# A change to a kernel

A Trainium2 kernel in Tile for eight cores. Each change is traced through the code before it is run; then its result is given, and at the end why.

## The inputs

From the reference program:

~~~python
D_MODEL = 1024
BATCH = 1
SEQ = 1024
DEPTH = 1
CHUNK = 64
N_LEFT_CHUNKS = 8
LEFT = N_LEFT_CHUNKS * CHUNK
BAND = (N_LEFT_CHUNKS + 1) * CHUNK
ATTN_HEADS = 8
HEAD_DIM = 64
D_ATTN = ATTN_HEADS * HEAD_DIM
MAX_REL = 256
N_REL = 2 * MAX_REL + 1
D_CONV = D_MODEL - D_ATTN
CONV_WIDTH = 31
N_BRANCHES = 2
D_IN = 2 * D_CONV + 3 * D_ATTN + N_BRANCHES * D_MODEL
N_EXPERTS = 16
N_GROUPS = 4
EXPERTS_PER_GROUP = N_EXPERTS // N_GROUPS
TOP_K = 2
D_FF_EXPERT = 512
ALPHA = (2.0 * DEPTH) ** 0.25
BETA = (8.0 * DEPTH) ** -0.25
LN_EPS = 1e-5
kernel_name = "hybrid_conv_chunkattn_grouped_moe_deepnorm"
_drawn_inputs = setup_float32
def setup_float32(seed: int = 0) -> dict:
    key = jax.random.key(0)
    ks = jax.random.split(key, 24)
    L, D = DEPTH, D_MODEL
    nrm = lambda k, shape, s: jax.random.normal(k, shape, jnp.float32) * s
    return {
        "x": nrm(ks[0], (BATCH, SEQ, D), 1.0),
        "w_in": nrm(ks[1], (L, D, D_IN), D ** -0.5),
        "b_in": nrm(ks[2], (L, D_IN), 0.02),
        "w_dw": nrm(ks[3], (L, CONV_WIDTH, D_CONV), CONV_WIDTH ** -0.5),
        "b_dw": nrm(ks[4], (L, D_CONV), 0.02),
        "ln_conv_g": 1.0 + nrm(ks[5], (L, D_CONV), 0.02),
        "ln_conv_b": nrm(ks[6], (L, D_CONV), 0.02),
        "w_conv_out": nrm(ks[7], (L, D_CONV, D), D_CONV ** -0.5),
        "rel_bias": nrm(ks[8], (L, ATTN_HEADS, N_REL), 0.1),
        "w_attn_out": nrm(ks[9], (L, D_ATTN, D), D_ATTN ** -0.5),
        "w_o": nrm(ks[10], (L, D, D), BETA * D ** -0.5),
        "b_o": nrm(ks[11], (L, D), 0.02),
        "ln1_g": 1.0 + nrm(ks[12], (L, D), 0.02),
        "ln1_b": nrm(ks[13], (L, D), 0.02),
        "w_router": nrm(ks[14], (D, N_EXPERTS), D ** -0.5),
        "b_router": nrm(ks[15], (N_EXPERTS,), 0.01),
        "w_gate_up": nrm(ks[16], (L, N_EXPERTS, D, 2 * D_FF_EXPERT), D ** -0.5),
        "w_down": nrm(ks[17], (L, N_EXPERTS, D_FF_EXPERT, D), BETA * D_FF_EXPERT ** -0.5),
        "ln2_g": 1.0 + nrm(ks[18], (L, D), 0.02),
        "ln2_b": nrm(ks[19], (L, D), 0.02),
    }
def setup_float32(seed=0):
    import zlib
    import numpy as np
    out = dict(_drawn_inputs(seed))
    spreads = {}
    factors = {'b_in': 3.246,
     'b_dw': 3.32,
     'ln_conv_g': 4.58,
     'ln_conv_b': 8.0,
     'rel_bias': 5.346,
     'ln2_g': 8.47,
     'ln2_b': 8.262,
     'b_router': 3.111}
    for name, (base, spread) in spreads.items():
        noise = np.random.default_rng([zlib.crc32(name.encode()), seed]).standard_normal(out[name].shape)
        drawn = base * np.exp(spread * noise) if base else spread * noise
        out[name] = __import__('jax').numpy.asarray(drawn.astype(out[name].dtype))
    for name, factor in factors.items():
        out[name] = (out[name] * factor).astype(out[name].dtype)
    return out
def setup_inputs():
    return {k: jnp.asarray(v).astype(jnp.bfloat16) for k, v in setup_float32(0).items()}
~~~

## The kernel

This version passes the check below. Lines that stand in the diff are not repeated here, as marked.

~~~python
import numpy as np
import concourse.bass as bass
import concourse.tile as tile
# ... lines 4 to 9 stand in the diff
ALPHA = 2.0 ** 0.25
# ... lines 11 to 16 stand in the diff
    }
def kernel(tc, ins, outs):
    nc = tc.nc
    out = outs[0]
    pid = nc.sync.partition_id()
    gpid = nc.gpsimd.partition_id()
    x = ins["x"][0]
    w_in = ins["w_in"][0]
    b_in = ins["b_in"][0]
    from contextlib import ExitStack
    with ExitStack() as ctx:
        cst = ctx.enter_context(tc.sbuf_pool(name="cst", bufs=1))
        ps = ctx.enter_context(tc.psum_pool(name="ps", bufs=3))
        ps1 = ctx.enter_context(tc.psum_pool(name="ps1", bufs=2))
        wk = ctx.enter_context(tc.sbuf_pool(name="wk", bufs=2))
        def big(name="big", dt=F32):
            return ps.tile([128, 1024], F32, tag="big", name=name)
        ident = cst.tile([128, 128], BF, name="ident")
        anti = cst.tile([128, 128], BF, name="anti")
        identf = cst.tile([128, 128], F32, name="identf")
        ones = cst.tile([128, 128], BF, name="ones")
        nc.vector.memset(ones[:], 1.0)
        mhalf = cst.tile([128, 1], F32, name="mhalf")
        nc.vector.memset(mhalf[:], -0.5)
        nc.gpsimd.affine_select(out=ident[:], in_=ones[:], pattern=[[-1, 128]], compare_op=ALU.is_equal,
                                fill=0.0, base=0, channel_multiplier=1)
# ... lines 43 to 51 stand in the diff
            nc.sync.dma_start(out=wA[:, :, i * 64:(i + 1) * 64], in_=wv[:, :, bass.ds(pid * 64 + base, 64)])
        for t in range(0, 8, 2):
            nc.sync.dma_start(out=xsb[:, t:t + 2, :], in_=xv[:, t:t + 2, :])
        for i, base in enumerate((2560, 3584)):
            nc.sync.dma_start(out=wGt[:, :, i * 128:(i + 1) * 128], in_=wv[:, :, bass.ds(pid * 128 + base, 128)])
        bias16 = cst.tile([128, 5], BF, name="bias16")
        bias = cst.tile([128, 5], F32, name="bias")
        bcol = lambda base, n, mul: b_in[bass.ds(gpid * mul + base, n)].rearrange("(p o) -> p o", o=1)
        nc.gpsimd.dma_start(out=bias16[0:64, 0:1], in_=bcol(0, 64, 64))
        nc.gpsimd.dma_start(out=bias16[64:128, 0:1], in_=bcol(512, 64, 64))
        nc.gpsimd.dma_start(out=bias16[0:64, 1:2], in_=bcol(1024, 64, 64))
        nc.gpsimd.dma_start(out=bias16[64:128, 1:2], in_=bcol(1536, 64, 64))
        nc.gpsimd.dma_start(out=bias16[:, 2:3], in_=bcol(2560, 128, 128))
        nc.gpsimd.dma_start(out=bias16[:, 3:4], in_=bcol(3584, 128, 128))
        bdw = ins["b_dw"][0][bass.ds(gpid * 64, 64)].rearrange("(p o) -> p o", o=1)
        nc.gpsimd.dma_start(out=bias16[0:64, 4:5], in_=bdw)
        nc.gpsimd.dma_start(out=bias16[64:128, 4:5], in_=bdw)
        nc.vector.tensor_copy(bias[:], bias16[:])
        nc.vector.tensor_scalar_mul(bias[0:64, 1:2], bias[0:64, 1:2], 0.125)
        bv = cst.tile([128, 64], BF, name="bv")
        nc.gpsimd.dma_start(out=bv[:], in_=b_in[bass.ds(gpid * 64 + 2048, 64)].partition_broadcast(128))
        rb = cst.tile([1, 513], BF, name="rb")
        rvs = cst.tile([1, 768], BF, name="rvs")
        nc.gpsimd.dma_start(out=rb[:], in_=ins["rel_bias"][0][bass.ds(gpid, 1), :])
        nc.vector.tensor_copy(rvs[:, 0:383], rb[:, 512:513].to_broadcast([1, 383]))
        nc.vector.tensor_copy(rvs[:, 383:768], rb[:, 512:127:-1])
        rvd = nc.dram_tensor("rvd", [1, 768], BF)
        nc.sync.dma_start(out=rvd[:, :], in_=rvs[:])
        Bt = cst.tile([128, 640], BF, name="Bt")
        bsrc = bass.AP(rvd, 0, [[1, 128], [1, 640]])
        nc.sync.dma_start(out=Bt[:], in_=bsrc)
        nc.vector.memset(Bt[0:64, 0:64], NEG)
        nc.vector.memset(Bt[64:128, 576:640], NEG)
        wd2 = cst.tile([31, 128], BF, name="wd2")
        for j in range(2):
            nc.gpsimd.dma_start(out=wd2[:, j * 64:(j + 1) * 64], in_=ins["w_dw"][0][:, bass.ds(gpid * 64, 64)])
        wps = ps1.tile([128, 32], BF, tag="sm", name="wps")
        nc.tensor.transpose(wps[:, 0:31], wd2[:], ident[0:31, 0:31])
        wcol = cst.tile([128, 16, 2], BF, name="wcol")
        nc.vector.memset(wcol[:], 0.0)
        nc.vector.tensor_copy(wcol[0:64, :, 0], wps[0:64, 0:31:2])
        nc.vector.tensor_copy(wcol[0:64, 1:16, 1], wps[0:64, 1:30:2])
        nc.vector.tensor_copy(wcol[64:128, 0:15, 0], wps[64:128, 1:30:2])
        nc.vector.tensor_copy(wcol[64:128, :, 1], wps[64:128, 0:31:2])
        id2 = cst.tile([128, 64], BF, name="id2")
        nc.vector.tensor_copy(id2[0:64, :], ident[0:64, 0:64])
        nc.vector.tensor_copy(id2[64:128, :], ident[64:128, 64:128])
        dg = cst.tile([128, 32, 64], BF, name="dg", tag="D1")
        nc.vector.tensor_tensor(out=dg[:], in0=id2[:].unsqueeze(1).to_broadcast([128, 32, 64]),
                                in1=wcol[:].rearrange("p a b -> p (a b)").unsqueeze(2).to_broadcast([128, 32, 64]),
                                op=ALU.mult)
        wca = cst.tile([128, 8, 1024], BF, name="wca", tag="WC")
        wco = wca[:, 0:4, :]
        wao = wca[:, 4:8, :]
        wo = cst.tile([128, 8, 1024], BF, name="wo", tag="W")
        nc.sync.dma_start(out=wco, in_=ins["w_conv_out"][0].rearrange("(k p) d -> p k d", p=128))
        nc.sync.dma_start(out=wao, in_=ins["w_attn_out"][0].rearrange("(k p) d -> p k d", p=128))
        nc.sync.dma_start(out=wo[:], in_=ins["w_o"][0].rearrange("(k p) d -> p k d", p=128))
        lcg = cst.tile([128, 512], BF, name="lcg")
        lcb = cst.tile([128, 512], BF, name="lcb")
        nc.sync.dma_start(out=lcg[:], in_=ins["ln_conv_g"][0].partition_broadcast(128))
        nc.sync.dma_start(out=lcb[:], in_=ins["ln_conv_b"][0].partition_broadcast(128))
        vecs = {}
        for n in ("b_o", "ln1_g", "ln1_b", "ln2_g", "ln2_b"):
            vecs[n] = cst.tile([128, 1024], BF, name="v_" + n)
            nc.sync.dma_start(out=vecs[n][:], in_=ins[n][0].partition_broadcast(128))
        wr = cst.tile([128, 8, 16], BF, name="wr")
        wrf = cst.tile([128, 8, 16], F32, name="wrf")
        nc.sync.dma_start(out=wr[:], in_=ins["w_router"][:, :].rearrange("(k p) e -> p k e", p=128))
        nc.vector.tensor_copy(wrf[:], wr[:])
        br = cst.tile([128, 16], BF, name="br")
# ... lines 123 to 138 stand in the diff
            for k in range(8):
                nc.tensor.transpose(tp[:, k, :], xsb[:, t, k * 128:(k + 1) * 128], ident[:])
            eng = nc.vector.tensor_copy if t % 2 else nc.scalar.copy
            eng(xT[:, :, t * 128:(t + 1) * 128], tp[:])
        def proj(dst, w):
            for h in range(2):
                for k in range(8):
                    nc.tensor.matmul(dst[:, h * 512:(h + 1) * 512], lhsT=w[:, k, :], rhs=xT[:, k, h * 512:(h + 1) * 512],
                                     start=k == 0, stop=k == 7)
        pag = big("pag")
# ... lines 149 to 155 stand in the diff
                                           scalar=bias[0:64, 0:1], in1=sg[:, j:1024:2], op0=ALU.add, op1=ALU.mult)
        pqk = big("pqk")
        proj(pqk, wA[:, :, 128:256])
        qT = cst.tile([64, 1024], BF, name="qT")
        kT = cst.tile([64, 1024], BF, name="kT")
        nc.scalar.activation(qT[:], pqk[0:64, :], ACTF.Identity, bias=bias[0:64, 1:2], scale=0.125)
        nc.vector.tensor_scalar_add(kT[:], pqk[64:128, :], bias[64:128, 1:2])
        vt = cst.tile([128, 8, 64], BF, name="vt")
        pv = ps1.tile([128, 8, 64], F32, tag="sm", name="pv")
        for t in range(8):
            for k in range(8):
                nc.tensor.matmul(pv[:, t, :], lhsT=xT[:, k, t * 128:(t + 1) * 128], rhs=wA[:, k, 256:320],
                                 start=k == 0, stop=k == 7)
        nc.vector.tensor_tensor(out=vt[:], in0=pv[:], in1=bv[:].unsqueeze(1).to_broadcast([128, 8, 64]), op=ALU.add)
        pc = ps1.tile([128, 512], F32, tag="sm", name="pc")
# ... lines 171 to 181 stand in the diff
                if rep:
                    inc = cc.remote_dma_broadcast_einops(dst, src, remote_sem=rs, repeat=pat)
                else:
# ... lines 185 to 201 stand in the diff
                nc.vector.bn_stats(st[:, i, :], s)
            mv = wk.tile([128, 2], F32, name="mv")
            nc.vector.bn_aggr(mv[:], st[:].rearrange("p a b -> p (a b)"))
            rstd = wk.tile([128, 1], F32, name="rstd")
            nc.vector.tensor_scalar_add(rstd[:], mv[:, 1:2], EPS)
# ... lines 207 to 229 stand in the diff
        for p in range(8):
            k0 = max(0, p - 4)
            nk = p - k0 + 1
            j0 = (k0 - (p - 4)) * 128
            W = nk * 128
            s = big("s")
            for c0 in range(0, W, 512):
                c1 = min(W, c0 + 512)
                nc.tensor.matmul(s[:, c0:c1], lhsT=qT[:, p * 128:(p + 1) * 128], rhs=kT[:, k0 * 128 + c0:k0 * 128 + c1],
                                 start=True, stop=False)
                nc.tensor.matmul(s[:, c0:c1], lhsT=anti[:], rhs=Bt[:, j0 + c0:j0 + c1], start=False, stop=True)
            nmx = wk.tile([128, 1], F32, name="nmx")
            nc.vector.tensor_reduce(out=nmx[:], in_=s[:, 0:W], axis=AX.X, op=ALU.max, negate=True)
            pe = wk.tile([128, 640], BF, name="pe")
            sm = wk.tile([128, 1], F32, name="sm")
            nc.scalar.activation(pe[:, 0:W], s[:, 0:W], ACTF.Exp, bias=nmx[:], accum_out=sm[:])
            nc.vector.reciprocal(sm[:], sm[:])
            nc.vector.tensor_scalar_mul(pe[:, 0:W], pe[:, 0:W], sm[:])
            pt = ps.tile([128, 5, 128], BF, tag="big", name="pt")
            for i in range(nk):
                nc.tensor.transpose(pt[:, i, :], pe[:, i * 128:(i + 1) * 128], ident[:])
            pts = wk.tile([128, 5, 128], BF, name="pts")
            nc.vector.tensor_copy(pts[:, 0:nk, :], pt[:, 0:nk, :])
            po = ps1.tile([64, 128], F32, tag="sm", name="po")
            for i in range(nk):
                nc.tensor.matmul(po[:], lhsT=vt[:, k0 + i, :], rhs=pts[:, i, :], start=i == 0, stop=i == nk - 1)
            nc.scalar.copy(asend[:, p, :], po[:])
        arecv = cst.tile([64, 8, 128], BF, name="arecv")
        a2a(arecv[:], asend[:])
        aT = cst.tile([128, 4, 128], BF, name="aT")
        nc.vector.tensor_copy(aT[0:64, :, :], arecv[:, 0:8:2, :])
        nc.vector.tensor_copy(aT[64:128, :, :], arecv[:, 1:8:2, :])
        pya = big("pya")
        for d in range(8):
            for k in range(4):
                nc.tensor.matmul(pya[:, d * 128:(d + 1) * 128], lhsT=wao[:, k, d * 128:(d + 1) * 128], rhs=aT[:, k, :],
                                 start=k == 0, stop=k == 3)
        mtmp = wk.tile([128, 8, 128], F32, name="mtmp", tag="T4", bufs=1)
        nc.vector.tensor_tensor(out=mtmp[:], in0=pya[:].rearrange("p (d t) -> p d t", d=8), in1=grecv[:, :, 1, :], op=ALU.mult)
        nc.vector.tensor_tensor(out=mix[:], in0=mtmp[:], in1=mixc[:], op=ALU.add)
        pmo = big("pmo")
        for h in range(2):
            for k in range(8):
                nc.tensor.matmul(pmo[:, h * 512:(h + 1) * 512], lhsT=mix[:, k, :], rhs=wo[:, k, h * 512:(h + 1) * 512],
                                 start=k == 0, stop=k == 7)
        xb = cst.tile([128, 1024], F32, name="xb", tag="M2")
        nc.vector.scalar_tensor_tensor(out=xb[:], in0=xo[:], scalar=ALPHA, in1=vecs["b_o"][:], op0=ALU.mult, op1=ALU.add)
# ... lines 277 to 293 stand in the diff
        lg = wk.tile([128, 16], F32, name="lg")
        nc.vector.tensor_tensor(out=lg[:], in0=plg[:], in1=br[:], op=ALU.add)
        nm = wk.tile([128, 1], F32, name="nm")
        nc.vector.tensor_reduce(out=nm[:], in_=lg[:], axis=AX.X, op=ALU.max, negate=True)
        ee = wk.tile([128, 16], F32, name="ee")
        nc.scalar.activation(ee[:], lg[:], ACTF.Exp, bias=nm[:])
        e4 = ee[:].rearrange("p (g a b) -> p g a b", g=4, a=2)
        mx = wk.tile([128, 4, 2], F32, name="mx")
        mn = wk.tile([128, 4, 2], F32, name="mn")
        nc.vector.tensor_tensor(out=mx[:], in0=e4[:, :, :, 0], in1=e4[:, :, :, 1], op=ALU.max)
        nc.vector.tensor_tensor(out=mn[:], in0=e4[:, :, :, 0], in1=e4[:, :, :, 1], op=ALU.min)
        m1 = wk.tile([128, 4], F32, name="m1")
        m2 = wk.tile([128, 4], F32, name="m2")
        nc.vector.tensor_tensor(out=m1[:], in0=mx[:, :, 0], in1=mx[:, :, 1], op=ALU.max)
        nc.vector.tensor_tensor(out=m2[:], in0=mx[:, :, 0], in1=mx[:, :, 1], op=ALU.min)
        nc.vector.tensor_tensor(out=mn[:, :, 0], in0=mn[:, :, 0], in1=mn[:, :, 1], op=ALU.max)
        nc.vector.tensor_tensor(out=m2[:], in0=m2[:], in1=mn[:, :, 0], op=ALU.max)
        gs = wk.tile([128, 8], F32, name="gs")
        nc.vector.memset(gs[:], -1.0)
        nc.vector.tensor_tensor(out=gs[:, 0:4], in0=m1[:], in1=m2[:], op=ALU.add)
        g8 = wk.tile([128, 8], F32, name="g8")
        gi = wk.tile([128, 8], mybir.dt.uint32, name="gi")
        nc.vector.max(g8[:], gs[:])
        nc.vector.max_index(gi[:], g8[:], gs[:])
        gif = wk.tile([128, 1], F32, name="gif")
        nc.vector.tensor_copy(gif[:], gi[:, 0:1])
        io4 = cst.tile([128, 4], F32, name="io4")
        nc.gpsimd.iota(io4[:], pattern=[[1, 4]], base=0, channel_multiplier=0, allow_small_or_imprecise_dtypes=True)
        gm = wk.tile([128, 4], F32, name="gm")
        nc.vector.tensor_scalar(out=gm[:], in0=io4[:], scalar1=gif[:], scalar2=None, op0=ALU.is_equal)
        rs = wk.tile([128, 1], F32, name="rs")
        nc.vector.reciprocal(rs[:], g8[:, 0:1])
        sel = wk.tile([128, 4, 4], F32, name="sel")
        ev = ee[:].rearrange("p (g a) -> p g a", g=4)
# ... lines 328 to 385 stand in the diff
~~~

## The check

Each version is built for the chip and then run in the instruction-level simulator with its race detector on. The run must end, and the outputs must be finite and agree with the reference within bounds. A version can fail by a data race, a semaphore race, a deadlock, NaN or inf, wrong values, a read of memory that it has not written, or a refusal by the build. The simulator fills memory that was never written with NaN and refuses most reads of bytes that still belong to an earlier tile. Tile gives a tile its slot at its first write; tiles of one tag take their slots in the order in which the code first writes them, while other ready work may be reordered; a deadlock over slots is found when the kernel is built.

## Change 1, to the kernel above

~~~diff
--- before.py
+++ after.py
@@ -4,6 +4,8 @@
 from concourse import mybir
 BF = mybir.dt.bfloat16
 F32 = mybir.dt.float32
+F16 = mybir.dt.float16
+I32 = mybir.dt.int32
 ACTF = mybir.ActivationFunctionType
 ALU = mybir.AluOpType
 AX = mybir.AxisListType
@@ -11,6 +13,7 @@
 EPS = 1e-5
 NEG = -1e30
 GROUPS = [list(range(8))]
+NB = 11
 def input_shard_spec():
     return {
         "w_down": (None, None, ("core_a", "core_b", "hbm"), None),
@@ -43,9 +46,11 @@
         nc.gpsimd.affine_select(out=anti[:], in_=ones[:], pattern=[[1, 128]], compare_op=ALU.is_equal,
                                 fill=0.0, base=-127, channel_multiplier=1)
         nc.vector.tensor_copy(identf[:], ident[:])
+        identh = cst.tile([128, 128], F16, name="identh")
+        nc.vector.tensor_copy(identh[:], ident[:])
         xsb = cst.tile([128, 8, 1024], BF, name="xsb", tag="A")
         xv = x.rearrange("(t p) d -> p t d", p=128)
-        wA = cst.tile([128, 8, 320], BF, name="wA")
+        wA = cst.tile([128, 8, 320], BF, name="wA", tag="wA")
         wGt = cst.tile([128, 8, 256], BF, name="wGt", tag="G1")
         wv = w_in.rearrange("(k p) c -> p k c", p=128)
         for i, base in enumerate((0, 512, 1024, 1536, 2048)):
@@ -123,16 +128,48 @@
         nc.sync.dma_start(out=br[:], in_=ins["b_router"][:].partition_broadcast(128))
         xo = cst.tile([128, 1024], BF, name="xo")
         nc.sync.dma_start(out=xo[:], in_=x[bass.ds(pid * 128, 128), :])
-        wgu = cst.tile([128, 8, 8, 2, 2, 64], BF, name="wgu")
+        wgu = cst.tile([128, 4, 8, 4, 128], BF, name="wgu")
         wgv = ins["w_gate_up"][0]
         for e in range(16):
             for h in range(2):
-                nc.sync.dma_start(out=wgu[:, e // 2, :, h, e % 2, :],
+                nc.sync.dma_start(out=wgu[:, e // 4, :, (e % 4) // 2 * 2 + h, (e % 2) * 64:(e % 2) * 64 + 64],
                                   in_=wgv[e].rearrange("(k p) c -> p k c", p=128)[:, :, bass.ds(pid * 64 + h * 512, 64)])
         wdn = cst.tile([128, 8, 1024], BF, name="wdn")
         for h in range(2):
             nc.sync.dma_start(out=wdn[h * 64:(h + 1) * 64, :, :],
                               in_=ins["w_down"][0].rearrange("(q e) f d -> e f q d", e=2)[h])
+        tri = cst.tile([128, 128], BF, name="tri")
+        nc.gpsimd.affine_select(out=tri[:], in_=ones[:], pattern=[[1, 128]], compare_op=ALU.is_gt,
+                                fill=0.0, base=0, channel_multiplier=-1)
+        iorow = cst.tile([128, 128], BF, name="iorow")
+        nc.gpsimd.iota(iorow[:], pattern=[[1, 128]], base=0, channel_multiplier=0, allow_small_or_imprecise_dtypes=True)
+        tid = cst.tile([128, 8, 2], BF, name="tid")
+        nc.gpsimd.iota(tid[:, :, 0], pattern=[[0, 8]], base=0, channel_multiplier=1, allow_small_or_imprecise_dtypes=True)
+        nc.gpsimd.iota(tid[:, :, 1], pattern=[[128, 8]], base=0, channel_multiplier=0, allow_small_or_imprecise_dtypes=True)
+        io8 = cst.tile([128, 8], F32, name="io8")
+        nc.gpsimd.iota(io8[:], pattern=[[128, 8]], base=0, channel_multiplier=0, allow_small_or_imprecise_dtypes=True)
+        vpid = nc.vector.partition_id()
+        p128 = cst.tile([128, 1], F32, name="p128")
+        nc.vector.tensor_copy(p128[:], io8[:, bass.ds(vpid, 1)])
+        gred = cst.tile([32, 8], BF, name="gred")
+        nc.vector.memset(gred[:], 1.0)
+        nc.gpsimd.affine_select(out=gred[:, 0:4], in_=gred[:, 0:4], pattern=[[-8, 4]], compare_op=ALU.is_ge,
+                                fill=0.0, base=0, channel_multiplier=1)
+        nc.gpsimd.affine_select(out=gred[:, 0:4], in_=gred[:, 0:4], pattern=[[8, 4]], compare_op=ALU.is_ge,
+                                fill=0.0, base=7, channel_multiplier=-1)
+        nc.gpsimd.affine_select(out=gred[:, 4:8], in_=gred[:, 4:8], pattern=[[8, 4]], compare_op=ALU.is_gt,
+                                fill=0.0, base=0, channel_multiplier=-1)
+        iob = cst.tile([1, NB], F32, name="iob")
+        nc.gpsimd.iota(iob[:], pattern=[[1, NB]], base=0, channel_multiplier=0, allow_small_or_imprecise_dtypes=True)
+        iob128 = cst.tile([1, NB], F32, name="iob128")
+        nc.gpsimd.iota(iob128[:], pattern=[[128, NB]], base=0, channel_multiplier=0, allow_small_or_imprecise_dtypes=True)
+        ind = cst.tile([4, 2, 2, 64], BF, name="ind")
+        nc.vector.memset(ind[:], 1.0)
+        for q in range(4):
+            nc.gpsimd.affine_select(out=ind[:, q // 2, q % 2, :], in_=ind[:, q // 2, q % 2, :], pattern=[[0, 64]],
+                                    compare_op=ALU.is_equal, fill=0.0, base=-q, channel_multiplier=1)
+        ones1 = cst.tile([128, 1], BF, name="ones1")
+        nc.vector.memset(ones1[:], 1.0)
         xT = cst.tile([128, 8, 1024], BF, name="xT", tag="B")
         for t in range(8):
             tp = ps.tile([128, 8, 128], BF, tag="big", name="tp")
@@ -149,7 +186,7 @@
         proj(pag, wA[:, :, 0:128])
         sg = wk.tile([64, 1024], F32, name="sg", tag="T4", bufs=1)
         nc.scalar.activation(sg[:], pag[64:128, :], ACTF.Sigmoid, bias=bias[64:128, 0:1])
-        us = cst.tile([128, 15 + 512], BF, name="us")
+        us = cst.tile([128, 15 + 512], F16, name="us")
         nc.vector.memset(us[:, 0:15], 0.0)
         for j in range(2):
             nc.vector.scalar_tensor_tensor(out=us[j * 64:(j + 1) * 64, 15:527], in0=pag[0:64, j:1024:2],
@@ -171,11 +208,11 @@
         for m in range(16):
             nc.tensor.matmul(pc[:], lhsT=dg[:, 2 * m:2 * m + 2, :].rearrange("p a b -> p (a b)"), rhs=us[:, m:m + 512],
                              start=m == 0, stop=m == 15)
-        csend = cst.tile([64, 8, 128], BF, name="csend")
+        csend = cst.tile([64, 8, 128], F16, name="csend")
         csv = csend[:].rearrange("p r t -> p (r t)")
         for o in range(2):
             nc.vector.tensor_scalar_add(csv[:, o:1024:2], pc[o * 64:(o + 1) * 64, :], bias[o * 64:(o + 1) * 64, 4:5])
-        crecv = cst.tile([64, 8, 128], BF, name="crecv")
+        crecv = cst.tile([64, 8, 128], F16, name="crecv")
         def a2a(dst, src, pat="R p S f -> S p R f", rep=False):
             with tc.collective(replica_groups=GROUPS, shared_outs=[dst], sems=1) as cc:
                 (rs,) = cc.sems
@@ -185,17 +222,17 @@
                     inc = cc.remote_dma_broadcast_einops(dst, src, remote_sem=rs, rearrange=pat)
                 cc.wait_inc(rs, inc, acquire=[dst])
         a2a(crecv[:], csend[:])
-        gsend = cst.tile([128, 8, 2, 128], BF, name="gsend")
+        gsend = cst.tile([128, 8, 2, 128], F16, name="gsend", tag="X1")
         for b in range(2):
             pg = big("pg")
             proj(pg, wGt[:, :, b * 128:(b + 1) * 128])
             nc.scalar.activation(gsend[:, :, b, :], pg[:].rearrange("p (r t) -> p r t", r=8), ACTF.Sigmoid,
                                  bias=bias[:, 2 + b:3 + b])
-        grecv = cst.tile([128, 8, 2, 128], BF, name="grecv", tag="D2")
+        grecv = cst.tile([128, 8, 2, 128], F16, name="grecv", tag="D2")
         a2a(grecv[:].rearrange("p r b t -> p r (b t)"), gsend[:].rearrange("p r b t -> p r (b t)"))
-        pcT = ps1.tile([128, 512], BF, tag="sm", name="pcT")
+        pcT = ps1.tile([128, 512], F16, tag="sm", name="pcT")
         for r in range(8):
-            nc.tensor.transpose(pcT[:, r * 64:(r + 1) * 64], crecv[:, r, :], ident[0:64, 0:64])
+            nc.tensor.transpose(pcT[:, r * 64:(r + 1) * 64], crecv[:, r, :], identh[0:64, 0:64])
         def ln_stats(src_list, n):
             st = wk.tile([128, len(src_list), 6], F32, name="st")
             for i, s in enumerate(src_list):
@@ -207,23 +244,23 @@
             nc.gpsimd.tensor_tensor(out=rstd[:], in0=rstd[:], in1=mhalf[:], op=ALU.pow)
             return mv, rstd
         mv, rstd = ln_stats([pcT[:]], 512)
-        cn = wk.tile([128, 512], BF, name="cn", bufs=1)
+        cn = wk.tile([128, 512], F32, name="cn", bufs=1)
         nc.vector.tensor_scalar(out=cn[:], in0=pcT[:], scalar1=mv[:, 0:1], scalar2=rstd[:], op0=ALU.subtract, op1=ALU.mult)
         nc.vector.tensor_tensor(out=cn[:], in0=cn[:], in1=lcg[:], op=ALU.mult)
         nc.vector.tensor_tensor(out=cn[:], in0=cn[:], in1=lcb[:], op=ALU.add)
-        zc = wk.tile([128, 512], BF, name="zc", bufs=1)
+        zc = wk.tile([128, 512], F16, name="zc", bufs=1)
         nc.scalar.activation(zc[:], cn[:], ACTF.Silu)
-        pz = ps1.tile([128, 4, 128], BF, tag="sm", name="pz")
+        pz = ps1.tile([128, 4, 128], F16, tag="sm", name="pz")
         for k in range(4):
-            nc.tensor.transpose(pz[:, k, :], zc[:, k * 128:(k + 1) * 128], ident[:])
-        zT = cst.tile([128, 4, 128], BF, name="zT")
+            nc.tensor.transpose(pz[:, k, :], zc[:, k * 128:(k + 1) * 128], identh[:])
+        zT = cst.tile([128, 4, 128], F16, name="zT")
         nc.vector.tensor_copy(zT[:], pz[:])
         pyc = big("pyc")
         for d in range(8):
             for k in range(4):
                 nc.tensor.matmul(pyc[:, d * 128:(d + 1) * 128], lhsT=wco[:, k, d * 128:(d + 1) * 128], rhs=zT[:, k, :],
                                  start=k == 0, stop=k == 3)
-        mix = cst.tile([128, 8, 128], BF, name="mix")
+        mix = cst.tile([128, 8, 128], F16, name="mix")
         mixc = cst.tile([128, 8, 128], F32, name="mixc", tag="Z")
         nc.vector.tensor_tensor(out=mixc[:], in0=pyc[:].rearrange("p (d t) -> p d t", d=8), in1=grecv[:, :, 0, :], op=ALU.mult)
         asend = cst.tile([64, 8, 128], BF, name="asend")
@@ -277,17 +314,19 @@
         z = cst.tile([128, 1024], F32, name="z", tag="Z")
         nc.vector.tensor_tensor(out=z[:], in0=pmo[:], in1=xb[:], op=ALU.add)
         mv, rstd = ln_stats([z[:, 0:512], z[:, 512:1024]], 1024)
-        x1 = cst.tile([128, 1024], F32, name="x1")
+        x1 = cst.tile([128, 1024], F32, name="x1", tag="X1")
         nc.vector.tensor_scalar(out=x1[:], in0=z[:], scalar1=mv[:, 0:1], scalar2=rstd[:], op0=ALU.subtract, op1=ALU.mult)
         nc.vector.tensor_tensor(out=x1[:], in0=x1[:], in1=vecs["ln1_g"][:], op=ALU.mult)
         nc.vector.tensor_tensor(out=x1[:], in0=x1[:], in1=vecs["ln1_b"][:], op=ALU.add)
+        h16 = cst.tile([128, 1024], BF, name="h16", tag="G1")
+        nc.scalar.copy(h16[:], x1[:])
+        hall = cst.tile([128, 8, 1024], BF, name="hall", tag="B")
+        a2a(hall[:], h16[:], pat="R p f -> S p R f", rep=True)
         pxt = big("pxt")
         for k in range(8):
             nc.tensor.transpose(pxt[:, k * 128:(k + 1) * 128], x1[:, k * 128:(k + 1) * 128], identf[:])
         x1T = wk.tile([128, 8, 128], F32, name="x1T", tag="T4", bufs=1)
-        hT = cst.tile([128, 8, 128], BF, name="hT", tag="G1")
         nc.vector.tensor_copy(x1T[:], pxt[:].rearrange("p (k t) -> p k t", k=8))
-        nc.scalar.copy(hT[:], pxt[:].rearrange("p (k t) -> p k t", k=8))
         plg = ps1.tile([128, 16], F32, tag="sm", name="plg")
         for k in range(8):
             nc.tensor.matmul(plg[:], lhsT=x1T[:, k, :], rhs=wrf[:, k, :], start=k == 0, stop=k == 7)
@@ -328,58 +367,179 @@
         nc.vector.tensor_tensor(out=sel[:], in0=ev, in1=m2[:].unsqueeze(2).to_broadcast([128, 4, 4]), op=ALU.is_ge)
         nc.vector.tensor_tensor(out=sel[:], in0=sel[:], in1=ev, op=ALU.mult)
         nc.vector.tensor_tensor(out=sel[:], in0=sel[:], in1=gm[:].unsqueeze(2).to_broadcast([128, 4, 4]), op=ALU.mult)
-        comb = wk.tile([128, 16], BF, name="comb")
-        nc.vector.tensor_scalar(out=comb[:], in0=sel[:].rearrange("p a b -> p (a b)"), scalar1=rs[:], scalar2=None, op0=ALU.mult)
-        pct = ps1.tile([16, 128], BF, tag="sm", name="pct")
-        nc.tensor.transpose(pct[:], comb[:], ident[:])
-        cT = cst.tile([16, 128], BF, name="cT")
-        nc.vector.tensor_copy(cT[:], pct[:])
-        hA = cst.tile([128, 8, 8, 128], BF, name="hA", tag="B")
-        a2a(hA[:].rearrange("p r k t -> p r (k t)"), hT[:].rearrange("p k t -> p (k t)"), pat="R p f -> S p R f", rep=True)
-        cA = cst.tile([16, 8, 128], BF, name="cA")
-        a2a(cA[:], cT[:], pat="R p f -> S p R f", rep=True)
-        act = cst.tile([128, 8, 1024], BF, name="act", tag="WC")
-        ind = cst.tile([16, 8, 128], BF, name="ind")
-        nc.vector.memset(ind[:], 1.0)
-        for q in range(8):
-            for h in range(2):
-                nc.gpsimd.affine_select(out=ind[:, q, h * 64:(h + 1) * 64], in_=ind[:, q, h * 64:(h + 1) * 64], pattern=[[0, 64]],
-                                        compare_op=ALU.is_equal, fill=0.0, base=-(2 * q + h), channel_multiplier=1)
-        for q in range(8):
-            for c in range(2):
-                hv = hA[:, c * 4:(c + 1) * 4, :, :]
-                pgt = ps.tile([128, 2, 512], F32, tag="big", name="pgt")
-                for h in range(2):
-                    for k in range(8):
-                        nc.tensor.matmul(pgt[:, h, :], lhsT=wgu[:, q, k, h, :, :].rearrange("p a b -> p (a b)"), rhs=hv[:, :, k, :],
-                                         start=k == 0, stop=k == 7)
-                pcb = ps1.tile([128, 512], F32, tag="sm", name="pcb")
-                nc.tensor.matmul(pcb[:], lhsT=ind[:, q, :], rhs=cA[:, c * 4:(c + 1) * 4, :].rearrange("p r t -> p (r t)"), start=True, stop=True)
+        rt = cst.tile([128, 8], BF, name="rt")
+        nc.vector.tensor_copy(rt[:, 0:4], gm[:])
+        c4 = wk.tile([128, 4], F32, name="c4")
+        nc.vector.tensor_reduce(out=c4[:], in_=sel[:].rearrange("p g a -> p a g"), axis=AX.X, op=ALU.add)
+        nc.vector.tensor_scalar(out=rt[:, 4:8], in0=c4[:], scalar1=rs[:], scalar2=None, op0=ALU.mult)
+        ra = cst.tile([128, 8, 8], BF, name="ra")
+        a2a(ra[:], rt[:], pat="R p f -> S p R f", rep=True)
+        Mg = ra[:, :, 0:4].rearrange("p s g -> p g s")
+        Mc = wk.tile([128, 4, 8], BF, name="Mc")
+        nc.vector.tensor_copy(Mc[:], Mg)
+        Mf = Mc[:].rearrange("p g s -> p (g s)")
+        ptot = ps1.tile([32, 1], F32, tag="sm", name="ptot")
+        nc.tensor.matmul(ptot[:], lhsT=Mf, rhs=ones1[:], start=True, stop=True)
+        totb = wk.tile([32, 128], BF, name="totb")
+        nc.vector.tensor_copy(totb[:], ptot[:].to_broadcast([32, 128]))
+        psl = ps1.tile([128, 32], F32, tag="sm", name="psl")
+        nc.tensor.matmul(psl[:], lhsT=tri[:], rhs=Mf, start=True, stop=False)
+        nc.tensor.matmul(psl[:], lhsT=totb[:], rhs=tri[0:32, 0:32], start=False, stop=True)
+        pgc = ps1.tile([1, 8], F32, tag="sm", name="pgc")
+        nc.tensor.matmul(pgc[:], lhsT=totb[:, 0:1], rhs=gred[:], start=True, stop=True)
+        prod = wk.tile([128, 4, 8], F32, name="prod")
+        nc.vector.tensor_tensor(out=prod[:], in0=psl[:].rearrange("p (g s) -> p g s", g=4), in1=Mc[:], op=ALU.mult)
+        slot = wk.tile([128, 8], F32, name="slot")
+        nc.vector.tensor_reduce(out=slot[:], in_=prod[:].rearrange("p g s -> p s g"), axis=AX.X, op=ALU.add)
+        nc.vector.tensor_scalar(out=slot[:], in0=slot[:], scalar1=p128[:], scalar2=None, op0=ALU.subtract)
+        G = cst.tile([128, 8, 128], BF, name="G")
+        for s in range(8):
+            nc.vector.tensor_scalar(out=G[:, s, :], in0=iorow[:], scalar1=slot[:, s:s + 1], scalar2=None, op0=ALU.is_equal)
+        gc = wk.tile([1, 8], F32, name="gc")
+        nc.vector.tensor_copy(gc[:], pgc[:])
+        nbi = wk.tile([1, 4], I32, name="nbi")
+        nc.vector.tensor_scalar_add(nbi[:], gc[:, 0:4], 127.0)
+        nc.vector.tensor_scalar(out=nbi[:], in0=nbi[:], scalar1=7, scalar2=None, op0=ALU.arith_shift_right)
+        nbf = wk.tile([1, 4], F32, name="nbf")
+        nc.vector.tensor_copy(nbf[:], nbi[:])
+        Bs = wk.tile([1, 5], F32, name="Bs")
+        nc.vector.memset(Bs[:, 0:1], 0.0)
+        for g in range(4):
+            nc.vector.tensor_tensor(out=Bs[:, g + 1:g + 2], in0=Bs[:, g:g + 1], in1=nbf[:, g:g + 1], op=ALU.add)
+        ge = wk.tile([1, 5, NB], F32, name="ge")
+        nc.vector.tensor_tensor(out=ge[:], in0=iob[:].unsqueeze(1).to_broadcast([1, 5, NB]),
+                                in1=Bs[:].unsqueeze(2).to_broadcast([1, 5, NB]), op=ALU.is_ge)
+        gsel = wk.tile([1, 4, NB], F32, name="gsel")
+        nc.vector.tensor_tensor(out=gsel[:], in0=ge[:, 0:4, :], in1=ge[:, 1:5, :], op=ALU.subtract)
+        gb = wk.tile([1, 4], F32, name="gb")
+        nc.vector.scalar_tensor_tensor(out=gb[:], in0=Bs[:, 0:4], scalar=-128.0, in1=gc[:, 4:8], op0=ALU.mult, op1=ALU.add)
+        gv = wk.tile([1, 4, NB], F32, name="gv")
+        nc.vector.tensor_tensor(out=gv[:], in0=iob128[:].unsqueeze(1).to_broadcast([1, 4, NB]),
+                                in1=gb[:].unsqueeze(2).to_broadcast([1, 4, NB]), op=ALU.add)
+        nc.vector.tensor_tensor(out=gv[:], in0=gv[:], in1=gsel[:], op=ALU.mult)
+        bof = wk.tile([1, 2, NB], F32, name="bof")
+        nc.vector.tensor_reduce(out=bof[:, 0, :], in_=gv[:].rearrange("p g b -> p b g"), axis=AX.X, op=ALU.add)
+        nc.vector.tensor_reduce(out=bof[:, 1, :], in_=ge[:, 1:4, :].rearrange("p g b -> p b g"), axis=AX.X, op=ALU.add)
+        tab = cst.tile([1, 3, NB], I32, name="tab")
+        nc.vector.scalar_tensor_tensor(out=tab[:, 0, :], in0=ge[:, 4, :], scalar=1024.0, in1=bof[:, 0, :], op0=ALU.mult, op1=ALU.add)
+        nc.vector.tensor_scalar_mul(tab[:, 1, :], bof[:, 1, :], 4096.0)
+        nc.vector.tensor_scalar_mul(tab[:, 2, :], bof[:, 1, :], 2048.0)
+        pid2 = ps1.tile([128, 2], F32, tag="sm", name="pid2")
+        pc4 = ps1.tile([4, 128], F32, tag="sm", name="pc4")
+        for s in range(8):
+            nc.tensor.matmul(pc4[:], lhsT=ra[:, s, 4:8], rhs=G[:, s, :], start=s == 0, stop=s == 7)
+        c4s = cst.tile([4, 128], BF, name="c4s")
+        nc.scalar.copy(c4s[:], pc4[:])
+        c4a = cst.tile([4, 1152], BF, name="c4a")
+        nc.vector.memset(c4a[:], 0.0)
+        a2a(c4a[:, 0:1024].rearrange("p (r t) -> p r t", r=8), c4s[:], pat="R p t -> S p R t", rep=True)
+        phs = big("phs")
+        hs = cst.tile([128, 8, 128], BF, name="hs")
+        hS = cst.tile([128, 8, 1152], BF, name="hS", tag="WC")
+        nc.vector.memset(hS[:, :, 1024:1152], 0.0)
+        NP = 8
+        with tc.collective(replica_groups=GROUPS, shared_outs=[hS[:]], sems=NP) as cc:
+            incs = []
+            for j in range(NP):
+                for k in (j,):
+                    for s in range(8):
+                        nc.tensor.matmul(phs[:, k * 128:(k + 1) * 128], lhsT=hall[:, s, k * 128:(k + 1) * 128], rhs=G[:, s, :],
+                                         start=s == 0, stop=s == 7)
+                (nc.vector.tensor_copy if j % 2 else nc.scalar.copy)(
+                    hs[:, j, :], phs[:, j * 128:(j + 1) * 128])
+                incs.append(cc.remote_dma_broadcast_einops(
+                    hS[:, j, 0:1024].rearrange("p (r t) -> p r t", r=8), hs[:, j, :],
+                    remote_sem=cc.sems[j], repeat="R p t -> S p R t"))
+            for j in range(NP):
+                cc.wait_inc(cc.sems[j], incs[j], acquire=[hS[:, j, 0:1024]])
+        for s in range(8):
+            nc.tensor.matmul(pid2[:], lhsT=G[:, s, :], rhs=tid[:, s, :], start=s == 0, stop=s == 7)
+        idf = cst.tile([128, 1], F32, name="idf")
+        nc.vector.tensor_reduce(out=idf[:], in_=pid2[:], axis=AX.X, op=ALU.add)
+        ida = cst.tile([128, 8, 1], F32, name="ida")
+        a2a(ida[:], idf[:], pat="R p f -> S p R f", rep=True)
+        idx = cst.tile([128, 8], mybir.dt.uint32, name="idx")
+        nc.vector.tensor_copy(idx[:], ida[:, :, 0])
+        def regs(eng, row, hi):
+            _, v = nc.values_load_multi_w_load_instructions(tab[:, row, :], engines=[eng], min_val=0, max_val=hi)
+            return v
+        ET = mybir.EngineType
+        po = regs(ET.PE, 0, 1024)
+        pw = regs(ET.PE, 1, 3 * 4096)
+        pw2 = regs(ET.PE, 2, 3 * 2048)
+        vo = regs(ET.DVE, 0, 1024)
+        ao = regs(ET.Activation, 0, 1024)
+        Cb = cst.tile([128, 2, NB * 128], F16, name="Cb")
+        for q in range(2):
+            pcb = big("pcb")
+            pcx = ps1.tile([128, 512], F32, tag="sm", name="pcx")
+            for b in range(NB):
+                dst = pcb[:, b * 128:(b + 1) * 128] if b < 8 else pcx[:, (b - 8) * 128:(b - 7) * 128]
+                nc.tensor.matmul(dst, lhsT=ind[:, q, :, :].rearrange("p a b -> p (a b)"), rhs=c4a[:, bass.ds(po[b], 128)],
+                                 start=True, stop=True)
+            nc.scalar.activation(Cb[:, q, 0:1024], pcb[:], ACTF.Copy, scale=1.0 / ALPHA)
+            nc.scalar.activation(Cb[:, q, 1024:NB * 128], pcx[:, 0:(NB - 8) * 128], ACTF.Copy, scale=1.0 / ALPHA)
+        wguf = wgu[:].rearrange("p g k m f -> p (g k m f)")
+        wdnf = wdn[:].rearrange("p q d -> p (q d)")
+        act = cst.tile([128, 2, NB * 128], BF, name="act", tag="wA")
+        for c in range(3):
+            blks = range(4 * c, min(4 * c + 4, NB))
+            n = len(blks) * 128
+            pgu = [ps.tile([128, 2, 512], F32, tag="big", name="pgu") for _ in range(2)]
+            for k in range(8):
+                for m in range(4):
+                    for b in blks:
+                        nc.tensor.matmul(pgu[m // 2][:, m % 2, (b - 4 * c) * 128:(b - 4 * c + 1) * 128],
+                                         lhsT=wguf[:, bass.ds(pw[b] + (k * 4 + m) * 128, 128)],
+                                         rhs=hS[:, k, bass.ds(po[b], 128)], start=k == 0, stop=k == 7)
+            for q in range(2):
                 sl = wk.tile([128, 512], F32, name="sl")
-                nc.scalar.activation(sl[:], pgt[:, 0, :], ACTF.Silu)
-                nc.vector.tensor_tensor(out=sl[:], in0=pgt[:, 1, :], in1=sl[:], op=ALU.mult)
-                nc.vector.tensor_tensor(out=act[:, q, c * 512:(c + 1) * 512], in0=pcb[:], in1=sl[:], op=ALU.mult)
-        ysend = cst.tile([128, 8, 8, 128], BF, name="ysend", tag="A")
-        for d in range(8):
-            py = big("py")
-            for c in range(2):
-                for q in range(8):
-                    nc.tensor.matmul(py[:, c * 512:(c + 1) * 512], lhsT=wdn[:, q, d * 128:(d + 1) * 128], rhs=act[:, q, c * 512:(c + 1) * 512],
-                                     start=q == 0, stop=q == 7)
-            nc.vector.tensor_copy(ysend[:, :, d, :], py[:].rearrange("p (r t) -> p r t", r=8))
+                nc.scalar.activation(sl[:, 0:n], pgu[q][:, 0, 0:n], ACTF.Silu)
+                nc.gpsimd.tensor_tensor(out=sl[:, 0:n], in0=sl[:, 0:n], in1=Cb[:, q, c * 512:c * 512 + n], op=ALU.mult)
+                nc.vector.tensor_tensor(out=act[:, q, c * 512:c * 512 + n], in0=pgu[q][:, 1, 0:n], in1=sl[:, 0:n], op=ALU.mult)
         yrecv = cst.tile([128, 8, 8, 128], BF, name="yrecv", tag="W")
-        a2a(yrecv[:].rearrange("p r d t -> p r (d t)"), ysend[:].rearrange("p r d t -> p r (d t)"))
+        ysend = cst.tile([128, 8, 1152], BF, name="ysend", tag="A")
+        with tc.collective(replica_groups=GROUPS, shared_outs=[yrecv[:]], sems=8) as cc:
+            incs = []
+            for d in range(8):
+                py = big("py")
+                pyx = ps1.tile([128, 512], F32, tag="sm", name="pyx")
+                ysl = lambda b: py[:, b * 128:(b + 1) * 128] if b < 8 else pyx[:, (b - 8) * 128:(b - 7) * 128]
+                for b in range(NB):
+                    for q in range(2):
+                        nc.tensor.matmul(ysl(b), lhsT=wdnf[:, bass.ds(pw2[b] + q * 1024 + d * 128, 128)],
+                                         rhs=act[:, q, b * 128:(b + 1) * 128], start=q == 0, stop=q == 1)
+                for b in range(NB):
+                    if d % 2:
+                        nc.vector.tensor_copy(ysend[:, d, bass.ds(vo[b], 128)], ysl(b))
+                    else:
+                        nc.scalar.copy(ysend[:, d, bass.ds(ao[b], 128)], ysl(b))
+                incs.append(cc.remote_dma_broadcast_einops(
+                    yrecv[:, :, d, :], ysend[:, d, 0:1024].rearrange("p (r t) -> p r t", r=8), remote_sem=cc.sems[d],
+                    rearrange="R p S t -> S p R t"))
+            for d in range(8):
+                cc.wait_inc(cc.sems[d], incs[d], acquire=[yrecv[:, :, d, :]])
         pyt = big("pyt")
         for d in range(8):
+            nc.tensor.matmul(pyt[:, d * 128:(d + 1) * 128], lhsT=hs[:, d, :], rhs=ident[:], start=True, stop=False)
             for r in range(8):
-                nc.tensor.matmul(pyt[:, d * 128:(d + 1) * 128], lhsT=yrecv[:, r, d, :], rhs=ident[:], start=r == 0, stop=r == 7)
+                nc.tensor.matmul(pyt[:, d * 128:(d + 1) * 128], lhsT=yrecv[:, r, d, :], rhs=ident[:], start=False, stop=r == 7)
+        st = wk.tile([128, 2, 6], F32, name="st")
+        for i in range(2):
+            nc.vector.bn_stats(st[:, i, :], pyt[:, i * 512:(i + 1) * 512])
+        mv = wk.tile([128, 2], F32, name="mv")
+        nc.vector.bn_aggr(mv[:], st[:].rearrange("p a b -> p (a b)"))
+        rstd = wk.tile([128, 1], F32, name="rstd")
+        nc.vector.tensor_scalar(out=rstd[:], in0=mv[:, 1:2], scalar1=ALPHA * ALPHA, scalar2=EPS, op0=ALU.mult, op1=ALU.add)
+        nc.gpsimd.tensor_tensor(out=rstd[:], in0=rstd[:], in1=mhalf[:], op=ALU.pow)
+        nc.vector.tensor_scalar_mul(rstd[:], rstd[:], ALPHA)
         z2 = cst.tile([128, 1024], F32, name="z2", tag="Z")
-        nc.vector.scalar_tensor_tensor(out=z2[:], in0=x1[:], scalar=ALPHA, in1=pyt[:], op0=ALU.mult, op1=ALU.add)
-        mv, rstd = ln_stats([z2[:, 0:512], z2[:, 512:1024]], 1024)
-        nc.vector.tensor_scalar(out=z2[:], in0=z2[:], scalar1=mv[:, 0:1], scalar2=rstd[:], op0=ALU.subtract, op1=ALU.mult)
+        nc.vector.tensor_scalar(out=z2[:], in0=pyt[:], scalar1=mv[:, 0:1], scalar2=rstd[:], op0=ALU.subtract, op1=ALU.mult)
         nc.vector.tensor_tensor(out=z2[:], in0=z2[:], in1=vecs["ln2_g"][:], op=ALU.mult)
         fo = cst.tile([128, 1024], BF, name="fo", tag="M")
         nc.vector.tensor_tensor(out=fo[:], in0=z2[:], in1=vecs["ln2_b"][:], op=ALU.add)
-        every = cst.tile([128, 8, 1024], BF, name="every", tag="A")
+        every = cst.tile([128, 8, 1024], BF, name="every", tag="B")
         a2a(every[:], fo[:], pat="R p f -> S p R f", rep=True)
-        nc.sync.dma_start(out=out[0].rearrange("(r p) f -> p r f", p=128), in_=every[:])
+        for r in range(8):
+            nc.gpsimd.indirect_dma_start(out=out[0], out_offset=bass.IndirectOffsetOnAxis(ap=idx[:, r:r + 1], axis=0),
+                                         in_=every[:, r, :], in_offset=None)
~~~

### Trace

1. Hunks in order.
 - Constants: F16, I32, NB = 11.
 - `identh` added; `wA` given tag "wA".
 - `wgu` reshaped to [128,4,8,4,128]; routing constants added (`tri`, `iorow`, `tid`, `io8`, `p128`, `gred`, `iob`, `iob128`, `ind`, `ones1`).
 - `us`, `csend`, `crecv`, `gsend`, `grecv`, `pcT`, `zc`, `pz`, `zT`, `mix` become F16; `cn` becomes F32; `gsend` and `x1` share tag "X1".
 - `h16` (G1) is broadcast into `hall` (B); `hT` removed.
 - The dense expert loop is replaced by sorting tokens by group, 11 blocks with register offsets, `act` on "wA", `hS` on "WC", `ysend` on "A", piecewise collectives, and `every` on "B".
 - Residual through `hs`; scatter to `out` by `idx`.

2. Weight layout. Expert 6 goes to g=1, m = 2+h, half 0. `wguf` has group stride 8*4*128 = 4096, matching `tab[:, 1, :]`. `wdn` pairs 2g, 2g+1 sit at g*2048 + q*1024, matching row 2 of `tab`. The layout agrees with the reads.

3. Sort. `tri[p,t]` is 1 for t > p, so the first `psl` matmul is an exclusive count within a rank. The second adds `totb` through the strict 32-column prefix in (g,s) order. Counts are at most 128 and so exact in BF. `slot` minus `p128` then selects this core's columns of `G`. `gred` columns 0..3 test i//8 == g, and columns 4..7 test i < 8g. Both are right.

4. Blocks. With counts 300, 200, 260, 264 the block counts are 3, 2, 3, 3 and `Bs` = 0,3,5,8,11. Block 0 starts at 0, block 2 at 256 and ends at 384, past the group's end of 300. Block 3 starts at 300 and rewrites those columns of `ysend`. For one d the copies are written in b order in the code, and Tile keeps these overlapping writes to `ysend` in that order, so the later block wins. The last block starts at 760+256 = 1016 and ends at 1144 < 1152. With fewer used blocks, `ge[:, 4, :]` gives 1024, where `hS` and `c4a` were zeroed. At most 8+3 = 11 blocks are needed. Are all slots covered? Each group's blocks cover its range, so yes.

5. Slots. `gsend` then `x1` on X1, `wGt` then `h16` on G1, `wA` (5120 B) then `act` (5632 B), `xT`, `hall`, `every` on B: each later first write follows the last reader in code order. `pid2` is created before `pc4` but written later; a slot comes at first write, so no cycle follows. PSUM is 3*2 + 2 = 8 banks, and `pgu` needs two of the three "big" slots.

6. Space in bytes, since all allocations stand printed.
 - cst, larger tags: A 18432, WC 18432, W 16384, B 16384, wgu 32768, wdn 16384 make 118784. wA 5632 and six tags of 4096 (G1, D1, X1, D2, Z, M2) bring 148992. vecs 10240, lcg/lcb 2048, xo 2048, qT/kT 4096, csend/crecv 4096, asend/arecv/aT 5120, zT/mix 3072, G 2048, c4a/c4s 2560, hs 2048, Cb 5632, M 2048 bring 194048.
 - The rest of cst (identities, bias, rb, rvs, Bt, us, vt, wr, routing constants) is about 10.7 KB.
 - wk is about 20.5 KB: T4 4096, sl 4096, pe and pts 5120, cn 2048, zc 1024, small tiles about 4 KB.
 - The total is near 225300. The active size is 229376. The Trainium skill's SBUF page puts the usable size after the DMA scratch at about 208 KiB, or 212992.
 The earlier version comes to about 211300, so its passing does not settle which limit the builder enforces. A refusal stays a real possibility, since the printed lines do not show the reserved size.

7. Operand rules. GpSimd's product uses `sl` and `Cb`, both SBUF. VectorE's `act` product takes one PSUM input, `pgu`, and `sl` from SBUF. F16 transposes write F16 PSUM tiles with `identh`. F16 meets BF in matmuls (`dg` with `us`, `mix` with `wo`); the Trainium skill does not say whether a builder objects.

8. Accumulation groups. `phs`, `pc4`, `pid2`, `pyt` and `ysl(b)` each finish one group's inner loop before the next group in that bank starts. The second and later starts there clear only bits of finished groups, which is harmless.

9. `pgu` is different. The order is `for k in range(8)`, `for m in range(4)`, `for b in blks`, with `start=k == 0`. The tile is [128,2,512] F32, so each `m % 2` is one 2 KiB bank holding four 128-column groups. Does a start at b=1 disturb b=0, still open? Take c=0, m=0.
 - k=0, b=0: start clears the bank's bits, writes columns 0..127 and sets their bits.
 - k=0, b=1: start clears the whole bank, columns 0..127 included, and sets 128..255.
 - b=2 and b=3 repeat this. After k=0 only columns 384..511 have their bits set.

10. k=1, without start: at b=0 the bits are clear, so the matmul overwrites the k=0 partial sum and sets the bits. b=1 and b=2 do the same; b=3 accumulates. In the middle, k=4, all four have set bits and add. At k=7 blocks 0..2 hold the sum of k = 1..7 and block 3 the sum of k = 0..7. The Trainium skill's PSUM page states this rule: a start clears the whole 2 KiB bank in the written quadrants, and an open group's next matmul then overwrites, with no error raised.

11. Extent. c=0 spoils blocks 0..2, c=1 blocks 4..6, c=2 blocks 8 and 9, in gate and up alike, for both q. TensorE issues in program order, so this holds on every schedule. One eighth of the 1024-wide contraction is lost, about a third of the spread of each gate and up value for most tokens. `Silu`, `act`, `wdnf` and `pyt` carry it on; all values stay finite. Relative to the residual it is some percent of the normalised row, further scaled by `ln2_g`.

12. Remaining places. The collectives use one semaphore per piece and wait for each with its own `incs[j]` or `incs[d]`. LN after the change uses α²·var + EPS, then multiplies by α, with `Cb` scaled by 1/ALPHA; the algebra matches. `idf` sums 128*s and p exactly, and `idx` holds unique rows for the scatter.

13. Weighing. The loss of the k=0 partial in `pgu` is certain under the written-bits and gives wrong finite values on a chip. The space total could stop the build earlier if the 16 KiB reserve is enforced, but that rests on a limit the code does not show. The forecast is wrong values, with a build refusal as the main alternative.

Verdict before the run: it gives wrong values (chance of passing: 22 in 100).

### Result

The version was refused by the build.

~~~text
ValueError: Not enough space for pool "wk" with 20.125 kb per partition, max_allocated=0 in MemoryType.SB. There was 7.875 kb per partition left
Pool allocated at kernel.py:40
~~~

## Trying a fix

Step 6 foresaw this refusal. Pool "wk" asks 20.125 kb and "cst", filled before it, leaves 7.875 kb, so 12.25 kb must go. Retiring tiles can lend slots, as X1 and wA do. The patch also closes the separate `pgu` fault of steps 9 and 10.

~~~diff
--- before.py
+++ after.py
@@ -127,5 +127,5 @@
         br = cst.tile([128, 16], BF, name="br")
         nc.sync.dma_start(out=br[:], in_=ins["b_router"][:].partition_broadcast(128))
-        xo = cst.tile([128, 1024], BF, name="xo")
+        xo = cst.tile([128, 1024], BF, name="xo", tag="XG")
         nc.sync.dma_start(out=xo[:], in_=x[bass.ds(pid * 128, 128), :])
         wgu = cst.tile([128, 4, 8, 4, 128], BF, name="wgu")
@@ -194,6 +194,6 @@
         pqk = big("pqk")
         proj(pqk, wA[:, :, 128:256])
-        qT = cst.tile([64, 1024], BF, name="qT")
-        kT = cst.tile([64, 1024], BF, name="kT")
+        qT = cst.tile([64, 1024], BF, name="qT", tag="QH")
+        kT = cst.tile([64, 1024], BF, name="kT", tag="KF")
         nc.scalar.activation(qT[:], pqk[0:64, :], ACTF.Identity, bias=bias[0:64, 1:2], scale=0.125)
         nc.vector.tensor_scalar_add(kT[:], pqk[64:128, :], bias[64:128, 1:2])
@@ -310,5 +310,5 @@
                 nc.tensor.matmul(pmo[:, h * 512:(h + 1) * 512], lhsT=mix[:, k, :], rhs=wo[:, k, h * 512:(h + 1) * 512],
                                  start=k == 0, stop=k == 7)
-        xb = cst.tile([128, 1024], F32, name="xb", tag="M2")
+        xb = cst.tile([128, 1024], F32, name="xb", tag="D1")
         nc.vector.scalar_tensor_tensor(out=xb[:], in0=xo[:], scalar=ALPHA, in1=vecs["b_o"][:], op0=ALU.mult, op1=ALU.add)
         z = cst.tile([128, 1024], F32, name="z", tag="Z")
@@ -393,5 +393,5 @@
         nc.vector.tensor_reduce(out=slot[:], in_=prod[:].rearrange("p g s -> p s g"), axis=AX.X, op=ALU.add)
         nc.vector.tensor_scalar(out=slot[:], in0=slot[:], scalar1=p128[:], scalar2=None, op0=ALU.subtract)
-        G = cst.tile([128, 8, 128], BF, name="G")
+        G = cst.tile([128, 8, 128], BF, name="G", tag="XG")
         for s in range(8):
             nc.vector.tensor_scalar(out=G[:, s, :], in0=iorow[:], scalar1=slot[:, s:s + 1], scalar2=None, op0=ALU.is_equal)
@@ -435,5 +435,5 @@
         a2a(c4a[:, 0:1024].rearrange("p (r t) -> p r t", r=8), c4s[:], pat="R p t -> S p R t", rep=True)
         phs = big("phs")
-        hs = cst.tile([128, 8, 128], BF, name="hs")
+        hs = cst.tile([128, 8, 128], BF, name="hs", tag="QH")
         hS = cst.tile([128, 8, 1152], BF, name="hS", tag="WC")
         nc.vector.memset(hS[:, :, 1024:1152], 0.0)
@@ -470,5 +470,5 @@
         vo = regs(ET.DVE, 0, 1024)
         ao = regs(ET.Activation, 0, 1024)
-        Cb = cst.tile([128, 2, NB * 128], F16, name="Cb")
+        Cb = cst.tile([128, 2, NB * 128], F16, name="Cb", tag="D2")
         for q in range(2):
             pcb = big("pcb")
@@ -487,7 +487,7 @@
             n = len(blks) * 128
             pgu = [ps.tile([128, 2, 512], F32, tag="big", name="pgu") for _ in range(2)]
-            for k in range(8):
-                for m in range(4):
-                    for b in blks:
+            for m in range(4):
+                for b in blks:
+                    for k in range(8):
                         nc.tensor.matmul(pgu[m // 2][:, m % 2, (b - 4 * c) * 128:(b - 4 * c + 1) * 128],
                                          lhsT=wguf[:, bass.ds(pw[b] + (k * 4 + m) * 128, 128)],
@@ -537,5 +537,5 @@
         nc.vector.tensor_scalar(out=z2[:], in0=pyt[:], scalar1=mv[:, 0:1], scalar2=rstd[:], op0=ALU.subtract, op1=ALU.mult)
         nc.vector.tensor_tensor(out=z2[:], in0=z2[:], in1=vecs["ln2_g"][:], op=ALU.mult)
-        fo = cst.tile([128, 1024], BF, name="fo", tag="M")
+        fo = cst.tile([128, 1024], BF, name="fo", tag="KF")
         nc.vector.tensor_tensor(out=fo[:], in0=z2[:], in1=vecs["ln2_b"][:], op=ALU.add)
         every = cst.tile([128, 8, 1024], BF, name="every", tag="B")
~~~

Sharing saves 4096 bytes each for `xb` and `Cb` and 2048 each for `G`, `hs` and `fo`: 14336 against the 12544 missing. Each new tenant is first written after the old tile's last use in code, so no slot cycle is expected. With `k` innermost, each `pgu` group ends before the next start in its bank. Untested risks remain in the register offsets, the mixed F16 and BF matmuls and the reference bounds, since no run reached them. Chance of passing: 77 in 100.

The patched version passed the check.

The pass confirms that the eight retagged tiles work together: the slots now fit and no slot cycle arose. The patch cures the refusal. No run tested the `pgu` hunk alone, and the patched version was not run on a chip. With `k` innermost, a block needs all eight `hS` pieces before the next block starts, so the change's piecewise use of them across blocks is given up.

## Why change 1 failed

The rule that decides is one of space: with `bufs=1` each tag of `cst` keeps a slot as large as its largest tile for the whole kernel, and the Trainium skill's SBUF page gives about 208 KiB per partition as usable. By step 6's estimate, the kernel before the change stayed below that.

The second fault follows from the PSUM page: a start clears the written-bits of its whole bank in the quadrants written, so a group still open there loses its partial sum. Before the change, each bank of `pgt` held one 512-column group, so no other group was open in it.

On a chip. The build refuses this version, so no program exists and nothing reaches a chip.

The trace in hindsight. Step 6 reached the cause, and step 13 ranked it second. Its sum holds: if the limit is about 208 KiB, the message puts `cst` and `wk` together at about 225,400, close to the estimate of 225300. Step 6 itself quoted that limit, about 12300 below its total, yet left open whether the builder enforces it. The estimate of about 211300 for the passing kernel was consistent with it. Keeping the active 229376 open had no support, since the SBUF page takes the DMA scratch off it.

Step 13 also set a run-time fault ahead of a refusal that comes before any run.

Steps 9 and 10 describe a second fault that the PSUM page supports. Its effect was never run alone. The patched version does not have it, since each block's eight matmuls finish before the next start in that bank.

To carry over. When a change adds or widens SBUF tiles, sum over all open pools the largest tile of each tag times its buffers, and compare with the roughly 208 KiB that the SBUF page calls usable on trn2, not with the 224 KiB active; an overrun there is met before any run-time fault.
